# A change to a kernel

A Trainium2 kernel in raw Bass. Each change is traced through the code before it is run; then its result is given, and at the end why.

## The inputs

From the reference program:

~~~python
D_MODEL = 1024
BATCH = 1
SEQ = 256
DEPTH = 2
HG_HEADS = 4
HG_DK = 128
HG_DV = 128
HG_F = HG_HEADS * HG_DK
HG_V = HG_HEADS * HG_DV
HG_CHUNK = 64
SB_HEADS = 8
SB_DH = 64
SB_W = SB_HEADS * SB_DH
SB_BLOCK = 128
PEER_HEADS = 8
PEER_NKEYS = 128
PEER_N = PEER_NKEYS * PEER_NKEYS
PEER_DKEY = 128
PEER_TOPK = 16
PEER_TOK_BLOCK = 16
DN_ALPHA = (2.0 * DEPTH) ** 0.25
DN_BETA = (8.0 * DEPTH) ** -0.25
LN_EPS = 1e-5
RMS_EPS = 1e-6
IN_SIZES = (HG_F, HG_F, HG_V, HG_V, SB_W, SB_W, SB_W, D_MODEL, D_MODEL)
IN_WIDTH = sum(IN_SIZES)
IN_SPLITS = tuple(int(s) for s in np.cumsum(IN_SIZES)[:-1])
GRID_W = 64
CTX_LEN = 256
N_MIXERS = 2
N_HEADS = 16
N_KV_HEADS = 4
HEAD_DIM = D_MODEL // N_HEADS
GROUP = N_HEADS // N_KV_HEADS
Q_DIM = N_HEADS * HEAD_DIM
KV_DIM = N_KV_HEADS * HEAD_DIM
WINDOW = 128
BLOCK = 128
ROPE_THETA = 10000.0
ROPE_QUARTER = HEAD_DIM // 4
CONV_WIDTH = 3
D_FF = 2816
N_MOD = 9
NEG_INF = -1e30
HALF_STEP = 0.5
_drawn_inputs = setup_inputs
def setup_inputs(seed=0):
    out = dict(first_inputs(seed))
    for name, value in second_inputs(seed + 1).items():
        if name != "x":
            out[name + "_2"] = value
    return out
def setup_inputs(seed=0):
    import zlib
    import numpy as np
    out = dict(_drawn_inputs(seed))
    spreads = {}
    factors = {'b_ada': 4.563, 'lb_logits': 8.0, 'hg_norm_g': 32.316, 'attn_sink_2': 8.0}
    for name, (base, spread) in spreads.items():
        noise = np.random.default_rng([zlib.crc32(name.encode()), seed]).standard_normal(out[name].shape)
        drawn = base * np.exp(spread * noise) if base else spread * noise
        out[name] = jnp.asarray(drawn.astype(out[name].dtype))
    for name, factor in factors.items():
        out[name] = (out[name] * factor).astype(out[name].dtype)
    return out
~~~

## The kernel

This version passes the check below. Parts that the changes do not touch are left out, as marked.

~~~python
import math
from contextlib import ExitStack
import numpy as np
import concourse.bass as bass
from concourse import mybir
F32 = mybir.dt.float32
U32 = mybir.dt.uint32
F32R = mybir.dt.float32r
ALU = mybir.AluOpType
ACT = mybir.ActivationFunctionType
AX_X = mybir.AxisListType.X
P = 128
D = 1024
KC = D // P
SEQ = 256
# ... lines 16 to 23 left out
PEER_HEADS = 8
TOPK = 16
# ... lines 26 to 45 left out
        self.sem = sem
        self.base = 0
    def at(self, k):
        return self.base + k
class Steps:
    def __init__(self, eng, count):
        self.eng, self.count, self.n = eng, count, count.base
    def tick(self, ins):
        ins.then_inc(self.count.sem, 1)
        self.n += 1
        self.count.base = self.n
    def wait(self):
        self.eng.wait_ge(self.count.sem, self.n)
    def link(self, ins):
        self.tick(ins)
        self.wait()
# ... lines 62 to 88 left out
class WeightStream:
# ... lines 90 to 104 left out
    def group(self, after=0):
        at = self.now + after
# ... lines 107 to 119 left out
        at = g.starts(2 * half)
        return self.raw[:, 2 * parity + half, (c0 - at) * g.cols:(c1 - at) * g.cols]
    def load(self, sp, at, t, parity):
        g = self.groups[at]
        for half in range(2):
# ... lines 125 to 130 left out
            dst = self.raw_part(g, parity, half, c0, c1).rearrange("p (c n) -> p c n", n=g.cols)
            sp.dma_start(dst, g.source(t, c0, c1)).then_inc(self.landed[2 * parity + half], 32)
    def feed(self, sp, f=0, n=None):
# ... lines 134 to 136 left out
        done = f + 2
        if left >= 8:
            with sp.Fori(done // 2, done // 2 + left // 2) as i:
                for j in range(2):
                    self.load(sp, self.now, i * 2 + j, (g.first + j) % 2)
            done += left // 2 * 2
        for t in range(done, min(n + 2, g.n)):
            self.load(sp, self.now, t, (g.first + t) % 2)
        if n == g.n:
            self.ahead_loads(sp, self.now + 1)
    def ahead_loads(self, sp, at):
        if at < len(self.groups):
            for t in range(2):
                self.load(sp, at, t, (self.groups[at].first + t) % 2)
# ... lines 151 to 181 left out
        parity, at = g.place(j, turn)
# ... lines 183 to 204 left out
    return w[bass.ds(t, 1), :, c0:c1, :].rearrange("o p c n -> (o p) c n")
EVEN = (2, 2, 2, 2)
DOWN = (3, 3, 3, 2)
def build(nc, a, out):
    ctx = ExitStack()
    with ctx:
        _build(nc, ctx, a, out)
def _build(nc, ctx, a, out):
    def sb(name, shape, dt=F32):
        return ctx.enter_context(nc.sbuf_tensor(name, shape, dt))
    def signal(name):
        return Signal(ctx.enter_context(nc.semaphore(name)))
    raw = sb("raw", [P, 4, 2 * QUARTER])
    w_hi = sb("w_hi", [P, QUARTERS, QUARTER], F32R)
    w_lo = sb("w_lo", [P, QUARTERS, QUARTER], F32R)
    x_tok = sb("x_tok", [P, TT, D])
    z_tok = sb("z_tok", [P, TT, D])
    y_tok = sb("y_tok", [P, TT, D])
    hT_hi = sb("hT_hi", [P, KC, SEQ], F32R)
    hT_lo = sb("hT_lo", [P, KC, SEQ], F32R)
    hT = (hT_hi, hT_lo)
    ident = sb("ident", [P, P])
    tri = sb("tri", [P, P])
    before = sb("before", [P, P])
    before_neg = sb("before_neg", [P, P])
    ones = sb("ones", [P, P])
    level_mask = sb("level_mask", [P, len(LEVELS) + 1, P], U32)
    iota16 = sb("iota16", [P, TOPK])
    vcol = sb("vcol", [P, 4, P])
    cond = sb("cond", [P, KC, STRIP])
    strip_sum = sb("strip_sum", [P, 4])
    adacol = sb("adacol", [P, DEPTH, 48])
    modcol = sb("modcol", [P, DEPTH, 72, 2])
    scol = sb("scol", [P, KC])
    bcol = sb("bcol", [P, KC])
    lbcol = sb("lbcol", [P, DEPTH, 2, HG_HEADS])
    stat = sb("stat", [P, 64])
    eps = sb("eps", [P, 1])
    rows = sb("rows", [P, 3, D])
    context_kT = sb("context_kT", [P, 4, SEQ])
    context_v = sb("context_v", [P, TT, NKV * HD])
    ps = ctx.enter_context(nc.psum_tensor("ps", [P, 4, 1024], F32))
    arena, parts, side = None, None, None
    outer, inner = ExitStack(), ExitStack()
    ctx.enter_context(outer)
    ctx.enter_context(inner)
    def begin_parts(name, size, dt=F32R, side_size=0):
        nonlocal parts, side
        inner.close()
        side = None
        if side_size:
            side = inner.enter_context(nc.sbuf_tensor(f"side_{name}", [P, side_size], F32))
        parts = None
        if size:
            parts = inner.enter_context(nc.sbuf_tensor(f"parts_{name}", [P, size], dt))
    def begin_stretch(name, arena_size, parts_size, side_size=0):
        nonlocal arena
        inner.close()
        outer.close()
        arena = outer.enter_context(nc.sbuf_tensor(f"arena_{name}", [P, arena_size], F32))
        begin_parts(name, parts_size, F32R, side_size)
    def carve(*shapes, of=None):
        whole = arena if of is None else of
        at, out_ = 0, []
        for shape in shapes:
            n = math.prod(shape)
            v = whole[:, at:at + n]
            if len(shape) > 1:
                names = [f"d{i}" for i in range(len(shape))]
                v = v.rearrange(f"p ({' '.join(names)}) -> p {' '.join(names)}",
                                **{m: s for m, s in zip(names[1:], shape[1:])})
            out_.append(v)
            at += n
        assert at <= whole.shape[1], (at, whole.shape)
        return out_
    used = signal("quarters_used")
    whole_used = signal("whole_halves_used")
    hi_made = signal("quarters_rounded")
    lo_made = signal("quarters_split")
    unit_free = [signal(f"unit_free_{u}") for u in range(2)]
# ... lines 285 to 290 stand in the diff
    vec_ready = signal("vec_ready")
    act_ready = signal("act_ready")
    cols_ready = signal("cols_ready")
    halves_landed = [ctx.enter_context(nc.semaphore(f"half_landed_{k}")) for k in range(4)]
    GR = 8
    row_landed = [signal(f"rows_landed_{s}") for s in range(GR)]
    row_used = signal("row_used")
    turned = signal("turned")
    masked = signal("masked")
    expd = signal("exponentials_made")
    normalised = signal("normalised")
    summed = signal("summed")
    dots_kept = signal("dots_kept")
    tile_in_psum = signal("tile_in_psum")
    mod_rows = signal("mod_rows")
    mod_turned = signal("mod_turned")
    mod_copied = signal("mod_copied")
    weights = WeightStream(raw, w_hi, w_lo, halves_landed, hi_made, lo_made, used, whole_used)
    def w(name, l):
        return a[name][l]
    CHUNK_KV = 2 * 512
    def modulation_tiles(*ranges):
        each = [(w_, t) for w_, t0, t1 in ranges for t in range(t0, t1)]
        return len(each), lambda t, c0, c1: one_tile(*each[t], c0, c1)
    n, source = modulation_tiles((w("w_ada", 0), 0, ADA_FIRST))
    weights.add("ada0", n, EVEN, 512, source, False)
    def add_block_1(l):
        weights.add(f"in{l}", 7, EVEN, 512, columns(
            w("w_in", l), [0, 512, 2048, 2560, 1024, 1536, 3072]))
        n, source = modulation_tiles(
            (w("w_ada", l), ADA_FIRST, 12),
            (w("w_ada", 1), 0, ADA_FIRST) if l == 0 else (w("w_mod_2", 1), 0, MOD_BESIDE))
        assert n == sum(BESIDE_MIXERS[l])
        weights.add(f"beside{l}", n, EVEN, 512, source, False)
        weights.add(f"gates{l}", 4, EVEN, 512, columns(w("w_in", l), range(3584, 5632, 512)))
        up = [w("w_up_a", l), w("w_up_b", l)]
        weights.add(f"up{l}", 2, (1, 1, 1, 1), 1024, lambda t, c0, c1, up=up:
                    one_tile(up[t], 0, c0, c1))
        weights.add(f"o{l}", 2, EVEN, 512, columns(w("w_o", l), range(0, 1024, 512)))
        weights.add(f"pq{l}", 2, EVEN, 512, columns(w("w_pq", l), range(0, 1024, 512)))
    def add_ffn(name, l, k, split=True):
        gu, down_ = a["ffn_w_gu_2"][l, k], a["ffn_w_down_2"][l, k]
        weights.add(f"gu_{name}", 11, EVEN, 512,
                    lambda t, c0, c1: one_tile(gu, t, c0, c1), split)
        weights.add(f"down_{name}", 8, DOWN, 256,
                    lambda t, c0, c1: one_tile(down_, t, c0, c1), split)
    def add_conv(name, split=True):
        weights.add(f"conv_{name}", 6, EVEN, 512,
                    columns(a["conv_w_in_2"][0], range(0, 3072, 512)), split)
        weights.add(f"convout_{name}", 2, EVEN, 512,
                    columns(a["conv_w_out_2"][0], range(0, 1024, 512)), split)
    for l in range(DEPTH):
        add_block_1(l)
        at = MOD_BESIDE * l
        weights.add(f"mod{l}", 18 - at, EVEN, 512,
                    columns(w("w_mod_2", l), range(at * 512, 9216, 512)), False)
        if l == 0:
            add_ffn("z00", 0, 0, False)
            add_conv("z", False)
            add_ffn("z01", 0, 1, False)
        else:
            add_ffn("z10", 1, 0, False)
            kv = a["attn_w_qkv_2"][0, CHUNK_KV // 512]
            weights.add("kv_z", 2, EVEN, 256, lambda t, c0, c1:
                        kv[:, c0:c1, t * 256:(t + 1) * 256], False)
    add_ffn("x00", 0, 0)
    add_conv("x")
    add_ffn("x01", 0, 1)
    add_ffn("x10", 1, 0)
    weights.add("qkv", 3, EVEN, 512, columns(a["attn_w_qkv_2"][0], range(0, 1536, 512)))
    weights.add("attn_o", 2, EVEN, 512, columns(a["attn_w_o_2"][0], range(0, 1024, 512)))
    add_ffn("x11", 1, 1)
    begin_stretch("setup", 1024, 0)
    vrows = carve((4, P))[0]
    V_C, V_C2, V_CCTX, V_BADA = 0, 8, 16, 24
    V_BMOD = 0
    V_LB, V_HGG = 0, 8
    V_NG, V_CW = 16, 112
# ... lines 369 to 381 stand in the diff
            small(vrows[V_HGG:V_HGG + 8, 3, :], a["hg_norm_g"].rearrange("l (r p) -> (l r) p", p=P))
            small(vrows[V_NG:V_NG + 96, 3, :], a["norm_g_2"].rearrange("l k (r p) -> (l k r) p", p=P))
# ... lines 384 to 406 stand in the diff
            act.wait_ge(vec_ready.sem, vec_ready.at(1))
            for k, at in enumerate((V_C, V_C2, V_CCTX)):
                ins = act.activation(cond[:, :, k], vcol[:, 0, at:at + 8], ACT.Silu)
            ins.then_inc(act_ready.sem, 1)
        @block.vector
        def _(dve):
# ... lines 413 to 425 stand in the diff
            for u in range(2):
                dve.memset(stat[:, u:u + 1], 0.0).then_inc(unit_free[u].sem, 1)
            dve.memset(stat[:, 2:3], 0.0).then_inc(row_used.sem, GR)
            dve.memset(stat[:, 3:4], 0.0).then_inc(used.sem, QUARTERS)
            v.tick(dve.memset(eps[:], RMS_EPS))
            dve.memset(stat[:, 5:6], 0.0).then_inc(dots_kept.sem, 1)
    pe_done.base += 4
    vec_ready.base += 1
    act_ready.base += 1
    with nc.Block(no_gpsimd_drain=True) as block:
        @block.scalar
        def _(act):
            s = Steps(act, act_step)
            s.link(act.activation(lbcol[:, 1, 0, :], lbcol[:, 1, 0, :], ACT.Sigmoid, scale=-1.0))
        @block.vector
        def _(dve):
            dve.wait_ge(act_step.sem, act_step.base)
            for l in range(DEPTH):
                dve.tensor_scalar(lbcol[:, l, 1, :], lbcol[:, l, 0, :], -1.0, 1.0,
                                  ALU.mult, ALU.add)
    def unit_wait(eng, j, turn):
        eng.wait_ge(unit_free[j].sem, turn + unit_free[j].at(1))
    def units_used(n):
        for u in range(2):
            unit_free[u].base += (n + 1 - u) // 2
    def passes(w_parts, x_parts):
        (wh, wl), (xh, xl) = w_parts, x_parts
        return ((wh, xh), (wh, xl), (wl, xh))
    def product(pe, out_, x_slices, w_slices, weights_stay, start, stop):
        combos = passes(w_slices, x_slices) if len(w_slices) == 2 else [w_slices + x_slices]
        for n, (wv, xv) in enumerate(combos):
            stay, move = (wv, xv) if weights_stay else (xv, wv)
            mm = pe.matmul(out_, stay, move, start=start and n == 0,
                           stop=stop and n == len(combos) - 1, skip_group_check=True)
        return mm
    def project_features(pe, t, bank, x_parts, j=None, turn=None):
        g = weights.group()
        last = sum(g.chunks) - 1
        if j is None:
            j, turn = t % 2, t // 2
        for start, n, parts in weights.sections(pe, t, j, turn):
            for b in range(g.cols // P):
                for c in range(n):
                    row = start + c
                    mm = product(pe, bank(b), [x[:, row, :] for x in x_parts],
                                 [w_[:, c, b * P:(b + 1) * P] for w_ in parts], True,
                                 row == 0 and b % 2 == 0, row == last)
            weights.section_done(mm)
    def project_tokens(pe, t, place, x_parts, chunk0=0, opens=True, closes=True):
        g = weights.group()
        last = sum(g.chunks) - 1
        for start, n, parts in weights.sections(pe, t, t % 2, t // 2):
            for m in range(TT):
                for c in range(n):
                    row = start + c
                    mm = product(pe, place(m),
                                 [x[:, chunk0 + row, m * P:(m + 1) * P] for x in x_parts],
                                 [w_[:, c, :] for w_ in parts], False,
                                 opens and row == 0, closes and row == last)
            weights.section_done(mm)
    def blocks_of(unit):
        return lambda b: ps[:, unit, b * SEQ:(b + 1) * SEQ]
    def tiles_of(unit, width=512):
        return lambda m: ps[:, unit, m * 512:m * 512 + width]
    def split_ahead(act=None, dve=None, tile=None):
        if not weights.group().split:
            return
        if act is not None:
            weights.split_hi(act, weights.next_tile(*tile))
        if dve is not None:
            weights.split_lo(dve, weights.next_tile(*tile))
    def product_wait(eng, t):
        weights.wait_product(eng, t)
    def strip_products(pe, unit, start, part, chunks):
        for c in range(chunks):
            k = start + c
            at = STRIP * (k % STRIPS)
            mm = pe.matmul(ps[at:at + STRIP, unit, 0:512], cond[:, k, :], part[:, c, :],
                           start=k < STRIPS, stop=k >= KC - STRIPS, skip_group_check=True)
        return mm
    def ada_modulation(l):
        n = ADA_FIRST
        dst, bias = adacol[:, l, :], vcol[:, 0, V_BADA + 48 * l:V_BADA + 48 * (l + 1)]
# ... lines 509 to 511 left out
        with nc.Block(no_gpsimd_drain=True) as block:
# ... lines 513 to 516 left out
            def _(pe):
# ... lines 518 to 532 left out
                pe.wait_ge(tokens_loaded.sem, 32)
# ... lines 534 to 541 left out
            def _(dve):
                def tile(t, j, turn):
                    if j == 1:
                        for back in (1, 0):
# ... lines 546 to 548 left out
                            dve.tensor_tensor(dst[:, at], ps[:, 1 - back, 512:516], bias[:, at],
# ... lines 550 to 556 left out
    def modulated_features(src, scale, shift, full, gain=None):
        normed = y_tok
        with nc.Block(no_gpsimd_drain=True) as block:
            @block.tensor
            def _(pe):
                tokens = src if gain is None else normed
                for t in range(TT):
                    if gain is not None:
                        pe.wait_ge(vec_ready.sem, vec_ready.at(2 + t))
                    for c in range(KC):
                        mm = pe.transpose(ps[:, t, c * P:(c + 1) * P],
                                          tokens[:, t, c * P:(c + 1) * P], ident[:])
                    mm.then_inc(pe_done.sem, 1)
            @block.scalar
            def _(act):
# ... lines 572 to 577 left out
                for c in range(KC):
                    s_.tick(act.activation(full[:, c, 0:P], ps[:, 0, c * P:(c + 1) * P], ACT.Identity,
# ... lines 580 to 583 left out
            def _(dve):
# ... lines 585 to 587 left out
                else:
                    dve.scalar_tensor_tensor(out=scol[:], in0=scale, scalar=1.0, in1=gain,
                                             op0=ALU.add, op1=ALU.mult).then_inc(cols_ready.sem, 1)
                    for t in range(TT):
                        v.tick(dve.tensor_tensor_reduce(normed[:, t, :], src[:, t, :], src[:, t, :],
# ... lines 593 to 599 left out
                    for t in range(TT):
                        dve.tensor_scalar(normed[:, t, :], src[:, t, :], stat[:, 4 + t:5 + t], None,
# ... lines 602 to 604 left out
                for c in range(KC):
                    v.tick(dve.tensor_scalar(full[:, c, P:SEQ], ps[:, 1, c * P:(c + 1) * P],
# ... lines 607 to 610 left out
                v.tick(dve.tensor_tensor(hT_lo[:], full, hT_hi[:].bitcast(F32), ALU.subtract))
# ... lines 612 to 617 left out
    def context_norm(scale, shift, gain, full, experts, heads):
        normed = y_tok
        with nc.Block(no_gpsimd_drain=True) as block:
            fetching(block, experts, heads)
            @block.tensor
            def _(pe):
                for t in range(TT):
                    pe.wait_ge(act_ready.sem, act_ready.at(2 + t))
                    for c in range(KC):
                        mm = pe.transpose(ps[:, t, c * P:(c + 1) * P],
                                          normed[:, t, c * P:(c + 1) * P], ident[:])
                    mm.then_inc(pe_done.sem, 1)
            @block.scalar
            def _(act):
                s_ = Steps(act, act_step)
                for t in range(TT):
                    s_.link(act.activation(normed[:, t, :], z_tok[:, t, :], ACT.Square,
# ... lines 635 to 638 left out
                for t in range(TT):
                    act.activation(normed[:, t, :], z_tok[:, t, :], ACT.Copy,
# ... lines 641 to 662 left out
    def broadcast_row(pe, column, unit):
        for c in range(KC):
            mm = pe.matmul(ps[:, unit, c * P:(c + 1) * P], column(c).to_broadcast([P, P]), ident[:],
                           start=True, stop=True)
        return mm
    def input_projection(l, qa, sg, km, ia, ga, qb, kb, vb):
# ... lines 669 to 672 left out
        with nc.Block(no_gpsimd_drain=True) as block:
# ... lines 674 to 698 left out
            def _(dve):
                for t in range(n):
# ... lines 701 to 709 left out
                    else:
                        dst = flat.get(t, tokens.get(t)).rearrange("p h t -> p (h t)")
                        dve.tensor_copy(dst, ps[:, t % 2, :]).then_inc(unit_free[t % 2].sem, 1)
# ... lines 713 to 739 left out
    def hgrn(l, qa, sg, km, ia, ga, oaT, tmp, beside):
# ... lines 741 to 743 left out
        with nc.Block(no_gpsimd_drain=True) as block:
# ... lines 745 to 748 left out
            def _(pe):
# ... lines 750 to 772 left out
                for t in range(TT):
                    for h in range(HG_HEADS):
                        b = h * TT + t
                        dst = ps[:, 1, t * 512 + h * P:t * 512 + (h + 1) * P]
                        mm = pe.matmul(dst, scores[:, b * P:(b + 1) * P], ia[:, t, h * P:(h + 1) * P],
                                       start=True, stop=(t == 0))
                        if t == 1:
                            mm = pe.matmul(dst, cross[:, h * P:(h + 1) * P],
# ... lines 781 to 784 left out
                for h in range(HG_HEADS):
                    for t in range(TT):
                        mm = pe.transpose(ps[:, 0, h * SEQ + t * P:h * SEQ + (t + 1) * P],
                                          o[:, t, h * P:(h + 1) * P], ident[:])
# ... lines 789 to 806 left out
            def _(dve):
                v = Steps(dve, vec_step)
                v.tick(dve.memset(qe[:], 0.0))
                v.tick(dve.memset(ke[:], 0.0))
                v.tick(dve.memset(scores[:], 0.0))
                for h in range(HG_HEADS):
                    ins = dve.tensor_scalar(sg[:, h, :], sg[:, h, :], lbcol[:, l, 1, h:h + 1],
                                            lbcol[:, l, 0, h:h + 1], ALU.mult, ALU.add)
                    if h < HG_HEADS - 1:
                        v.tick(ins)
                v.wait()
                ins.then_inc(cols_ready.sem, 1)
                for h in range(HG_HEADS):
                    ins = dve.tensor_scalar(km[:, h, :], km[:, h, :], lbcol[:, l, 1, h:h + 1], None,
                                            ALU.mult)
                    if h < HG_HEADS - 1:
                        v.tick(ins)
                v.wait()
                ins.then_inc(vec_ready.sem, 1)
                dve.wait_ge(act_ready.sem, act_ready.at(1))
                for h in range(HG_HEADS):
                    for t in range(TT):
                        b = h * TT + t
                        v.tick(dve.tensor_tensor_scan(
# ... lines 831 to 841 left out
                for n, m in enumerate(LEVELS):
# ... lines 843 to 849 left out
                    v.tick(dve.tensor_tensor(e_hi, b_hi, mid, ALU.subtract))
# ... lines 851 to 891 left out
                for part in range(2):
                    for h in range(HG_HEADS):
                        gain = vcol[:, 3, V_HGG + 4 * l + h:V_HGG + 4 * l + h + 1]
                        src = ps[:, 0, h * SEQ:(h + 1) * SEQ]
                        if part == 0:
                            v.tick(dve.tensor_scalar(oaT[0][:, h, :], src, gain, None, ALU.mult))
                        else:
                            v.tick(dve.scalar_tensor_tensor(
                                out=oaT[1][:, h, :], in0=src, scalar=gain,
# ... lines 901 to 907 left out
    def stick_breaking(qb, kb, vb, obT, tmp, beside):
        Y, L, S = tmp
# ... lines 910 to 919 left out
        with nc.Block(no_gpsimd_drain=True) as block:
# ... lines 921 to 925 left out
            def _(pe):
                for g in range(groups):
# ... lines 928 to 948 left out
                    for n in range(4):
                        h = 4 * g + n
                        dst = ps[64 * (h % 2):64 * (h % 2) + 64, 0, (n // 2) * SEQ:(n // 2 + 1) * SEQ]
                        pe.matmul(dst, vb[:, 0, h * 64:(h + 1) * 64], S[:, n, 0:SEQ],
                                  start=True, stop=False, skip_group_check=True)
                        mm = pe.matmul(dst[:, P:SEQ], vb[:, 1, h * 64:(h + 1) * 64], S[:, n, SEQ:W_],
# ... lines 955 to 979 left out
            def _(dve):
# ... lines 981 to 1001 left out
                for _, _, dst, bias in beside.targets:
                    v.tick(dve.tensor_tensor(dst, dst, bias.unsqueeze(2).to_broadcast(dst.shape),
# ... lines 1004 to 1009 left out
    def merge(l, oaT, obT, gates):
        weights.begin(f"up{l}")
        with nc.Block(no_gpsimd_drain=True) as block:
# ... lines 1013 to 1016 left out
            def _(pe):
                for k, src in enumerate((oaT, obT)):
                    project_features(pe, k, lambda b, k=k: ps[:, 2 * k + b // 4,
                                                              b % 4 * SEQ:(b % 4 + 1) * SEQ], src)
# ... lines 1021 to 1027 left out
            def _(dve):
# ... lines 1029 to 1037 left out
                v.tick(dve.tensor_tensor(hT_lo[:], gates[:, 0:KC, :], hT_hi[:].bitcast(F32),
# ... lines 1039 to 1042 left out
    def residual_norm(dve, act_, v, pieces, gate, gain, shift):
        for t, c0, part in pieces:
            cols = slice(c0, c0 + 512)
            v.link(dve.tensor_tensor(y_tok[:, t, cols], part, gate[:, cols], ALU.mult))
            v.link(dve.scalar_tensor_tensor(out=x_tok[:, t, cols], in0=x_tok[:, t, cols],
                                            scalar=DN_ALPHA, in1=y_tok[:, t, cols],
                                            op0=ALU.mult, op1=ALU.add))
        for t in range(TT):
            for k in range(2):
                v.link(dve.bn_stats(stat[:, 16 + 12 * t + 6 * k:22 + 12 * t + 6 * k],
                                    x_tok[:, t, k * 512:(k + 1) * 512]))
# ... lines 1054 to 1059 left out
        for t in range(TT):
            v.link(dve.tensor_scalar(x_tok[:, t, :], x_tok[:, t, :], stat[:, 2 * t:2 * t + 1],
                                     stat[:, 8 + t:9 + t], ALU.subtract, ALU.mult))
            v.link(dve.tensor_tensor(x_tok[:, t, :], x_tok[:, t, :], gain, ALU.mult))
            v.tick(dve.tensor_tensor(x_tok[:, t, :], x_tok[:, t, :], shift, ALU.add))
    def load_rows(sp, l, k):
        sp.dma_start(rows[:, 1, :], a["ln_g"][l, k:k + 1, :].to_broadcast([P, D])) \
          .then_inc(loaded.sem, 16)
        sp.dma_start(rows[:, 2, :], a["ln_b"][l, k:k + 1, :].to_broadcast([P, D])) \
          .then_inc(loaded.sem, 16)
    def output_projection(l):
        weights.begin(f"o{l}")
        with nc.Block(no_gpsimd_drain=True) as block:
# ... lines 1073 to 1090 left out
            def _(dve):
# ... lines 1092 to 1095 left out
                dve.wait_ge(loaded.sem, loaded.at(32))
# ... lines 1097 to 1100 left out
        loaded.base += 32
# ... lines 1102 to 1105 left out
    def peer_queries(l, hf_tok, pqT, keys, keysT, sc):
        weights.begin(f"pq{l}")
        with nc.Block(no_gpsimd_drain=True) as block:
            @block.sync
            def _(sp):
                for half in range(2):
                    sp.dma_start(keys[:, :, half * 64:(half + 1) * 64],
                                 a["sub_keys"][l, half].rearrange("h n d -> n h d")) \
                      .then_inc(loaded.sem, 16)
                weights.feed(sp)
            @block.tensor
            def _(pe):
# ... lines 1118 to 1121 left out
                pe.wait_ge(loaded.sem, loaded.at(32))
                pe.wait_ge(act_ready.sem, act_ready.at(1))
                for h in range(PEER_HEADS):
                    mm = pe.transpose(ps[:, 2, h * P:(h + 1) * P], keys[:, h, :], ident[:])
# ... lines 1126 to 1138 left out
            def _(act):
# ... lines 1140 to 1144 left out
                for t in range(2):
                    ins = act.copy(pqT[:, 4 * t:4 * t + 4, :].rearrange("p b t -> p (b t)"),
                                   ps[:, t, :])
                    if t:
                        ins.then_inc(act_ready.sem, 1)
# ... lines 1150 to 1158 left out
            def _(dve):
# ... lines 1160 to 1163 left out
                for t in range(TT):
                    v.link(dve.tensor_tensor(hf_tok[:, t, :], x_tok[:, t, :], rows[:, 0, :], ALU.mult))
                    v.link(dve.tensor_tensor(hf_tok[:, t, :], hf_tok[:, t, :], rows[:, 1, :], ALU.add))
        loaded.base += 32
# ... lines 1168 to 1170 left out
    class SideModulation:
        def __init__(self, targets):
            self.targets = targets
            self.each = [(first, dst[:, 4 * t:4 * t + 4, :]) for n, first, dst, _ in targets
                         for t in range(n)]
            self.first, self.tiles = 0, 0
        def target(self, t):
            first, dst = self.each[self.first + t]
            picks = strip_sum[:, first:first + dst.shape[2]]
            return picks, dst, dst.shape[2], side[:, t % 2 * 512:(t % 2 + 1) * 512]
# ... lines 1181 to 1203 left out
        def copy_columns(self, act, t):
            act.wait_ge(mod_turned.sem, mod_turned.at(t + 1))
            _, dst, k, _ = self.target(t)
            act.copy(dst, ps[:, 2 + t % 2, 512:512 + 4 * k].rearrange("p (b k) -> p b k", k=k)) \
# ... lines 1208 to 1260 left out
    def peer_select(l, sc, best, bestf, cand, pos, p12, eq, sel, index, gate):
        tall = eq[:, 0, 0:PEER_HEADS * TOPK].rearrange("p (h k) -> p h k", k=TOPK)
        def top16(dve, v, values, idx, scores):
# ... lines 1264 to 1267 left out
            v.tick(dve.max_index(idx[:, 8:16], values[:, 8:16], scores))
# ... lines 1269 to 1272 left out
        with nc.Block(no_gpsimd_drain=True) as block:
# ... lines 1274 to 1286 left out
            def _(dve):
                v = Steps(dve, vec_step)
                for t in range(TT):
# ... lines 1290 to 1296 left out
                    v.tick(dve.tensor_tensor(
# ... lines 1298 to 1343 left out
                dst, bias = modcol[:, l, 72 - 4 * tiles:], vcol[:, 1 + l, V_BMOD + 72 - 4 * tiles:V_BMOD + 72]
                v.tick(dve.tensor_tensor(dst, dst, bias.unsqueeze(2).to_broadcast([P, 4 * tiles, 2]),
# ... lines 1346 to 1354 left out
    class Experts:
        def __init__(self, l, hf_tok, index, gate, grow, acts, small):
# ... lines 1357 to 1360 left out
            self.cell = small[:, 32:48]
            self.done, self.fetched = 0, 0
        def fetch(self, gp, heads):
            end = HEADS * TOPK
            upto = min(end, (self.done + heads) * TOPK + GR)
# ... lines 1366 to 1375 left out
        def enter_tile(self, dve, q):
# ... lines 1377 to 1379 left out
            if not up:
                ins = dve.tensor_copy(self.tile, self.hf_tok[:, t, :])
            else:
# ... lines 1383 to 1386 left out
                ins = dve.memset(self.tile, 0.0)
            ins.then_inc(tile_in_psum.sem, 1)
            dve.wait_ge(tile_in_psum.sem, tile_in_psum.at(n + 1))
        def use(self, dve, head, first, last, turn=0):
            q = self.done + head
# ... lines 1392 to 1417 left out
        def end_phase(self, heads):
            self.done += heads
        def alone(self, heads):
            with nc.Block(no_gpsimd_drain=True) as block:
                fetching(block, self, heads)
                @block.vector
                def _(dve):
                    head = 0
                    while head < heads:
                        n = min(heads - head, PEER_HEADS - (self.done + head) % PEER_HEADS)
                        if (self.done + head) % PEER_HEADS == 0:
                            self.enter_tile(dve, self.done + head)
# ... lines 1430 to 1433 left out
        def weigh(self):
            assert self.done == HEADS // 2
# ... lines 1436 to 1446 left out
        def end(self):
            assert self.done == HEADS
# ... lines 1449 to 1458 left out
    def peer_end(l, y):
        ahead = weights.first_tile(weights.group())
        with nc.Block(no_gpsimd_drain=True) as block:
# ... lines 1462 to 1475 left out
            def _(dve):
                v = Steps(dve, vec_step)
                dve.wait_ge(act_ready.sem, act_ready.at(1))
                dve.wait_ge(loaded.sem, loaded.at(32))
# ... lines 1480 to 1484 left out
        loaded.base += 32
# ... lines 1486 to 1488 left out
    def gate_up(name, h, hff, silu, prod, experts=None, heads=0):
        weights.begin(f"gu_{name}")
        split = weights.group().split
        with nc.Block(no_gpsimd_drain=True) as block:
# ... lines 1493 to 1512 left out
            def _(dve):
                v = Steps(dve, vec_step)
                start = v.n
                def tile(t, j, turn):
# ... lines 1517 to 1524 left out
                    else:
# ... lines 1526 to 1530 left out
                        v.tick(dve.tensor_tensor(hff[1][:, at], prod[:, j, :],
# ... lines 1532 to 1550 left out
    def add_and_norm(tok, parts_y, scale, shift, gain, full):
        normed = y_tok
        with nc.Block(no_gpsimd_drain=True) as block:
            @block.tensor
            def _(pe):
                for t in range(TT):
                    pe.wait_ge(vec_ready.sem, vec_ready.at(4 + t))
                    for c in range(KC):
                        mm = pe.transpose(ps[:, t, c * P:(c + 1) * P],
                                          normed[:, t, c * P:(c + 1) * P], ident[:])
                    mm.then_inc(pe_done.sem, 1)
            @block.scalar
            def _(act):
# ... lines 1564 to 1567 left out
                for t in range(TT):
                    act.wait_ge(vec_ready.sem, vec_ready.at(2 + t))
                    s_.link(act.activation(rows[:, 1 + t, :], tok[:, t, :], ACT.Square,
# ... lines 1571 to 1575 left out
                for c in range(KC):
                    s_.tick(act.activation(full[:, c, 0:P], ps[:, 0, c * P:(c + 1) * P], ACT.Identity,
# ... lines 1578 to 1581 left out
            def _(dve):
# ... lines 1583 to 1589 left out
                for t in range(TT):
# ... lines 1591 to 1593 left out
                    dve.tensor_tensor(tok[:, t, :], tok[:, t, :], y_tok[:, t, :], ALU.add) \
                       .then_inc(vec_ready.sem, 1)
                for t in range(TT):
                    dve.wait_ge(act_ready.sem, act_ready.at(2 + t))
                    v.link(dve.reciprocal(stat[:, 12 + t:13 + t], stat[:, 10 + t:11 + t]))
                    dve.tensor_scalar(normed[:, t, :], tok[:, t, :], stat[:, 12 + t:13 + t], None,
# ... lines 1600 to 1602 left out
                for c in range(KC):
                    v.tick(dve.tensor_scalar(full[:, c, P:SEQ], ps[:, 1, c * P:(c + 1) * P],
# ... lines 1605 to 1608 left out
                v.tick(dve.tensor_tensor(hT_lo[:], full, hT_hi[:].bitcast(F32), ALU.subtract))
# ... lines 1610 to 1613 left out
    def down(name, hff, experts=None, heads=0, row=None):
        weights.begin(f"down_{name}")
        width = 256
        def copy_group(eng, t):
            g = t // 2
            product_wait(eng, t)
            src = ps[:, g % 2, :].rearrange("p (t n) -> p t n", t=TT)[:, :, 0:width]
            copy_ = eng.copy if experts is not None else eng.tensor_copy
            copy_(y_tok[:, :, g * width:(g + 1) * width], src).then_inc(unit_free[g % 2].sem, 1)
# ... lines 1623 to 1707 left out
    def context_add(parts_y, experts, heads):
        with nc.Block(no_gpsimd_drain=True) as block:
# ... lines 1710 to 1716 left out
            def _(dve):
# ... lines 1718 to 1722 left out
                for t in range(TT):
# ... lines 1724 to 1726 left out
                    v.tick(dve.tensor_tensor(z_tok[:, t, :], z_tok[:, t, :], y_tok[:, t, :], ALU.add))
# ... lines 1728 to 1732 left out
    def add_normed(tok, gate, gain, weight):
        junk = rows[:, 1:3, :]
        with nc.Block(no_gpsimd_drain=True) as block:
            @block.vector
            def _(dve):
# ... lines 1738 to 1740 left out
                for t in range(TT):
                    v.tick(dve.tensor_tensor_reduce(junk[:, t, :], y_tok[:, t, :], y_tok[:, t, :],
# ... lines 1743 to 1749 left out
                for t in range(TT):
# ... lines 1751 to 1753 left out
                    v.link(dve.tensor_tensor(tok[:, t, :], tok[:, t, :], y_tok[:, t, :], ALU.add))
# ... lines 1755 to 1768 left out
    def gain_cols(l, k):
        at = V_NG + (l * 6 + k) * KC
        return vcol[:, 3, at:at + KC]
    def norm_in(l, k, gain):
        (full,) = carve((KC, SEQ))
        modulated_features(x_tok, mod_cols(l, k + 1, 0), lambda c: modcol[:, l, k * KC + c, 0:1],
# ... lines 1775 to 1778 left out
    def enter(before, l, k, gain):
        if before is None:
            norm_in(l, k, gain)
        else:
            (full,) = carve((KC, SEQ))
            add_and_norm(x_tok, before, mod_cols(l, k + 1, 0),
                         lambda c: modcol[:, l, k * KC + c, 0:1], gain_cols(l, gain), full)
    def ffn(name, before, l, k, gain, last=False):
# ... lines 1787 to 1792 left out
        if last:
            down(name, hff)
            add_normed(x_tok, *row)
# ... lines 1796 to 1805 left out
    def conv_projection(name, h, b_gate, u, up, experts=None, heads=0):
        weights.begin(f"conv_{name}")
        with nc.Block(no_gpsimd_drain=True) as block:
# ... lines 1809 to 1833 left out
            def _(dve):
                v = Steps(dve, vec_step)
                v.tick(dve.memset(up[:, :, 0:1], 0.0))
                v.tick(dve.memset(up[:, :, SEQ + 1:SEQ + 2], 0.0))
                for t in range(6):
# ... lines 1839 to 1844 left out
                    src = ps[:, t % 2, :].rearrange("p (b t) -> p b t", t=SEQ)
                    if t < 2:
                        dve.tensor_copy(b_gate[:, 4 * t:4 * t + 4, :], src).then_inc(unit_free[t % 2].sem, 1)
                    else:
                        at = slice(4 * (t - 4), 4 * (t - 3))
                        dve.tensor_tensor(up[:, at, 1:SEQ + 1], u[:, at, :], src, ALU.mult) \
# ... lines 1851 to 1855 left out
    def conv_taps(b_gate, up, y, h=None, experts=None, heads=0):
        with nc.Block(no_gpsimd_drain=True) as block:
            fetching(block, experts, heads)
            @block.vector
            def _(dve):
                v = Steps(dve, vec_step)
                def tap(k, c):
                    if k == 2:
                        return vcol[:, 1, 72 + c:73 + c]
                    at = V_CW + k * KC + c
                    return vcol[:, 3, at:at + 1]
                for c in range(KC):
                    v.tick(dve.tensor_scalar(y[:, c, :], up[:, c, 0:SEQ], tap(0, c), None, ALU.mult))
                for k in (1, 2):
                    v.wait()
                    for c in range(KC):
                        v.tick(dve.scalar_tensor_tensor(
# ... lines 1873 to 1875 left out
                if h is not None:
                    v.tick(dve.tensor_tensor(h, y, b_gate, ALU.mult))
# ... lines 1878 to 1882 left out
                v.tick(dve.tensor_tensor(hT_lo[:], y, hT_hi[:].bitcast(F32), ALU.subtract))
# ... lines 1884 to 1910 left out
    def rotate(dve, v, t, heads, out_, src, cos, sin, tmp):
        s5 = src.rearrange("p h (a two q) -> p h a two q", a=2, two=2)
# ... lines 1913 to 1922 left out
    def context_keys(h, kz, vz, kzT, experts, heads):
        weights.begin("kv_z")
        with nc.Block(no_gpsimd_drain=True) as block:
# ... lines 1926 to 1930 left out
            def _(pe):
# ... lines 1932 to 1934 left out
                for c in range(4):
                    for t in range(TT):
                        mm = pe.transpose(ps[:, 1, c * SEQ + t * P:c * SEQ + (t + 1) * P],
                                          kz[:, t, 2 * c:2 * c + 2, :], ident[:])
# ... lines 1939 to 1961 left out
    def copy_keys(dve, v, dst, head0, src):
        for t in range(TT):
            k4 = src[:, t, 0:256].rearrange("p (h d) -> p h d", d=HD)
            v.tick(dve.tensor_copy(dst[:, t, head0:head0 + 4, :], k4))
            pairs = src[:, t, 0:256].rearrange("p (c two d) -> p c two d", two=2, d=HD)
            out4 = dst[:, t, head0 + 4:head0 + 8, :].rearrange("p (c two) d -> p c two d", two=2)
            for e in range(2):
                v.tick(dve.tensor_copy(out4[:, :, e, :], pairs[:, :, 1 - e, :]))
        v.wait()
    def queries_and_keys(qk, rot, vx, qkT, cos, sin, tmp):
        heads = NQ + 2 * NKV
        weights.begin("qkv")
        with nc.Block(no_gpsimd_drain=True) as block:
            @block.sync
            def _(sp):
                sp.dma_start(cos, a["k_cos"]).then_inc(loaded.sem, 16)
                sp.dma_start(sin, a["k_sin"]).then_inc(loaded.sem, 16)
                weights.feed(sp)
            @block.tensor
            def _(pe):
# ... lines 1982 to 1984 left out
                for u in range(3):
                    for c in range(4):
                        for t in range(TT):
                            h = 8 * u + 2 * c
                            mm = pe.transpose(ps[:, u, c * SEQ + t * P:c * SEQ + (t + 1) * P],
                                              rot[:, t, h:h + 2, :], ident[:])
                    mm.then_inc(pe_done.sem, 1)
            @block.scalar
            def _(act):
                for k in range(2):
                    split_ahead(act=act, tile=(k, k, 0))
                    product_wait(act, k)
                    for t in range(TT):
                        ins = act.activation(qk[:, t, 8 * k:8 * k + 8, :],
# ... lines 1999 to 2001 left out
                ins.then_inc(act_ready.sem, 1)
# ... lines 2003 to 2007 left out
            def _(dve):
# ... lines 2009 to 2012 left out
                src = ps[:, 2, :].rearrange("p (t n) -> p t n", t=TT)
                copy_keys(dve, v, qk, NQ, src)
                v.tick(dve.tensor_copy(vx, src[:, :, 256:512]))
                dve.wait_ge(act_ready.sem, act_ready.at(1))
                dve.wait_ge(loaded.sem, loaded.at(32))
# ... lines 2018 to 2020 left out
        loaded.base += 32
# ... lines 2022 to 2025 left out
    def window_attention(qkT, kzT, vx, vz, s, pT, band, sink):
        with nc.Block(no_gpsimd_drain=True) as block:
            @block.sync
            def _(sp):
                sp.dma_start(band, a["k_band"]).then_inc(loaded.sem, 16)
                sp.dma_start(sink, a["attn_sink_2"].to_broadcast([P, NQ])).then_inc(loaded.sem, 16)
            @block.tensor
            def _(pe):
# ... lines 2034 to 2049 left out
                for h in range(NQ):
# ... lines 2051 to 2053 left out
                    for c in range(4):
                        for t in range(TT):
                            mm = pe.transpose(ps[:, 2, c * SEQ + t * P:c * SEQ + (t + 1) * P],
                                              s[:, h % 3, t, c * P:(c + 1) * P], ident[:])
# ... lines 2058 to 2062 left out
                    dst = ps[64 * (h % 2):64 * (h % 2) + 64, 3,
                             (h % 8 // 2) * SEQ:(h % 8 // 2 + 1) * SEQ]
                    for c in range(4):
                        values = (vx if c < 2 else vz)[:, c % 2, kv * HD:(kv + 1) * HD]
                        mm = pe.matmul(dst, values, pT[:, c, :], start=(c == 0), stop=(c == 3),
# ... lines 2068 to 2090 left out
            def _(dve):
                v = Steps(dve, vec_step)
                dve.wait_ge(loaded.sem, loaded.at(32))
# ... lines 2094 to 2123 left out
        loaded.base += 32
# ... lines 2125 to 2131 left out
    for l in range(DEPTH):
# ... lines 2133 to 2137 left out
        modulated_features(x_tok, adacol[:, l, 8:16], lambda c: adacol[:, l, c:c + 1],
# ... lines 2139 to 2144 left out
        at = 4 * ADA_FIRST
        beside = SideModulation([
            (12 - ADA_FIRST, 0, adacol[:, l, at:48].unsqueeze(2),
             vcol[:, 0, V_BADA + 48 * l + at:V_BADA + 48 * (l + 1)]),
            (ADA_FIRST, 0, adacol[:, 1, 0:at].unsqueeze(2), vcol[:, 0, V_BADA + 48:V_BADA + 48 + at])
            if l == 0 else
            (MOD_BESIDE, 1, modcol[:, 1, 0:4 * MOD_BESIDE],
             vcol[:, 2, V_BMOD:V_BMOD + 4 * MOD_BESIDE])])
# ... lines 2153 to 2164 left out
        hf_tok, index, gate, small, rest = carve((TT, D), (TT, PEER_HEADS, TOPK),
                                                 (TT, PEER_HEADS, TOPK), (128,), (8576,))
        modulated_features(x_tok, adacol[:, l, 32:40], lambda c: adacol[:, l, 24 + c:25 + c],
# ... lines 2168 to 2186 left out
        experts = Experts(l, hf_tok, flat_index, gate, grow, acts, small)
# ... lines 2188 to 2191 left out
        else:
# ... lines 2193 to 2196 left out
            experts.alone(HEADS // 2 - experts.done)
            experts.weigh()
        experts.alone(HEADS - experts.done)
# ... lines 2200 to 2214 left out
    with nc.Block(no_gpsimd_drain=True) as block:
        @block.sync
        def _(sp):
            sp.dma_start(out[0].rearrange("(t p) d -> p t d", p=P), x_tok[:]).then_inc(stored.sem, 16)
            sp.wait_ge(stored.sem, 16)
def constants():
# ... lines 2221 to 2224 left out
    tok = np.arange(SEQ)
    grid_w, quarter = 64, HD // 4
    freq = (np.float32(10000.0) ** (-np.arange(quarter, dtype=np.float32) / np.float32(quarter)))
    ang = np.stack([(tok // grid_w).astype(np.float32)[:, None] * freq,
                    (tok % grid_w).astype(np.float32)[:, None] * freq], axis=1)
# ... lines 2230 to 2232 left out
    q = tok.reshape(TT, P).T
    band[:, :, 0:SEQ] = np.where(np.abs(tok[None, None, :] - q[:, :, None]) <= 128, 0.0, NEG)
    f = np.float32
    return {
        "k_ident": (s == t).astype(f),
# ... lines 2238 to 2265 left out
_INS = ["x", "c", "w_ada", "b_ada", "w_in", "lb_logits", "hg_norm_g", "w_up_a", "w_up_b", "w_o",
        "w_pq", "sub_keys", "peer_u", "peer_v", "ln_g", "ln_b", "c_2", "ctx_2", "c_ctx_2",
# ... lines 2268 to 2283 left out
~~~

## The check

Each version is built for the chip and then run in the instruction-level simulator with its race detector on. The run must end, and the outputs must be finite and agree with the reference within bounds. A version can fail by a data race, a semaphore race, a deadlock, NaN or inf, wrong values, a read of memory that it has not written, or a refusal by the build. The simulator fills memory that was never written with NaN and refuses most reads of bytes that still belong to an earlier tile.

## Change 1, to the kernel above

~~~diff
--- before.py
+++ after.py
@@ -285,6 +285,7 @@
     vec_step = signal("vec_step")
     act_step = signal("act_step")
     loaded = signal("loaded")
+    first_loaded = signal("condition_and_identity_loaded")
     tokens_loaded = signal("tokens_loaded")
     stored = signal("stored")
     pe_done = signal("pe_done")
@@ -369,13 +370,19 @@
     with nc.Block(no_gpsimd_drain=True) as block:
         @block.sync
         def _(sp):
+            done = first_loaded
             def small(dst, src):
-                sp.dma_start(dst, src).then_inc(loaded.sem, 16)
-                loaded.base += 16
+                sp.dma_start(dst, src).then_inc(done.sem, 16)
+                done.base += 16
             small(vrows[V_C:V_C + 8, 0, :], a["c"].rearrange("a (r p) -> (a r) p", p=P))
             small(vrows[V_C2:V_C2 + 8, 0, :], a["c_2"].rearrange("a (r p) -> (a r) p", p=P))
             small(vrows[V_CCTX:V_CCTX + 8, 0, :], a["c_ctx_2"].rearrange("(r p) -> r p", p=P))
             small(vrows[V_BADA:V_BADA + 96, 0, :], a["b_ada"].rearrange("l (r p) -> (l r) p", p=P))
+            small(ident[:], a["k_ident"])
+            weights.ahead_loads(sp, 0)
+            done = loaded
+            sp.dma_start(x_tok[:], a["x"][0].rearrange("(t p) d -> p t d", p=P)) \
+              .then_inc(tokens_loaded.sem, 16)
             for l in range(DEPTH):
                 small(vrows[0:72, 1 + l, :], a["b_mod_2"][l].rearrange("(r p) -> r p", p=P))
             small(vrows[V_LB:V_LB + 8, 3, :], a["lb_logits"].rearrange("l (r p) -> (l r) p", p=P))
@@ -384,23 +391,22 @@
             cw = a["conv_w_2"][0].rearrange("k (r p) -> (k r) p", p=P)
             small(vrows[V_CW:V_CW + 16, 3, :], cw[0:16, :])
             small(vrows[72:80, 1, :], cw[16:24, :])
-            small(ident[:], a["k_ident"])
             small(tri[:], a["k_tri"])
             small(before[:], a["k_before"])
             small(before_neg[:], a["k_before_neg"])
             small(level_mask[:], a["k_levels"])
             small(iota16[:], a["k_iota16"])
             small(strip_sum[:], a["k_strip_sum"])
-            weights.ahead_loads(sp, 0)
-            for tok, src in ((x_tok, a["x"]), (z_tok, a["ctx_2"])):
-                sp.dma_start(tok[:], src[0].rearrange("(t p) d -> p t d", p=P)) \
-                  .then_inc(tokens_loaded.sem, 16)
+            sp.dma_start(z_tok[:], a["ctx_2"][0].rearrange("(t p) d -> p t d", p=P)) \
+              .then_inc(tokens_loaded.sem, 16)
         group_rows = (120, 80, 72, 128)
         @block.tensor
         def _(pe):
-            pe.wait_ge(loaded.sem, loaded.base)
+            pe.wait_ge(first_loaded.sem, first_loaded.base)
             for g, n in enumerate(group_rows):
-                pe.transpose(ps[:, 0, g * P:g * P + n], vrows[0:n, g, :], ident[0:n, 0:n]) \
+                if g == 1:
+                    pe.wait_ge(loaded.sem, loaded.base)
+                pe.transpose(ps[:, min(g, 1), g * P:g * P + n], vrows[0:n, g, :], ident[0:n, 0:n]) \
                     .then_inc(pe_done.sem, 1)
         @block.scalar
         def _(act):
@@ -413,13 +419,13 @@
             v = Steps(dve, vec_step)
             v.tick(dve.memset(ones[:], 1.0))
             v.link(dve.memset(cond[:], 0.0))
-            dve.wait_ge(pe_done.sem, pe_done.at(4))
             for g, n in enumerate(group_rows):
-                ins = dve.tensor_copy(vcol[:, g, 0:n], ps[:, 0, g * P:g * P + n])
-                if g < 3:
-                    v.tick(ins)
-            ins.then_inc(vec_ready.sem, 1)
-            dve.wait_ge(vec_ready.sem, vec_ready.at(1))
+                dve.wait_ge(pe_done.sem, pe_done.at(4 if g else 1))
+                ins = dve.tensor_copy(vcol[:, g, 0:n], ps[:, min(g, 1), g * P:g * P + n])
+                if g == 0:
+                    ins.then_inc(vec_ready.sem, 1)
+                else:
+                    v.link(ins)
             v.tick(dve.memset(lbcol[:, 0, 0, :], 0.0))
             v.link(dve.tensor_tensor(lbcol[:, 1, 0, :], vcol[:, 3, V_LB:V_LB + 4],
                                      vcol[:, 3, V_LB + 4:V_LB + 8], ALU.subtract))
~~~

### Trace

1. The hunks, in order.
 - Hunk 1: adds the semaphore `first_loaded`.
 - Hunk 2: `small` increments whatever `done` names, first `first_loaded`, later `loaded`. It moves the `ident` load up, `weights.ahead_loads(sp, 0)` (raw, `half_landed_k`) up, and the `x_tok` load up.
 - Hunk 3: drops the old `ident` load, the old `ahead_loads` and the two-token loop; `z_tok` goes last. PE waits `first_loaded`, then `loaded` at g == 1. Transposes of g = 1..3 go to `ps[:, 1, ...]`.
 - Hunk 4: DVE waits `pe_done` at 1 for g = 0 and at 4 for the rest; `vec_ready` moves from the g = 3 copy to the g = 0 copy; g = 1..3 are linked on `vec_step`; DVE's own wait on `vec_ready` is gone.

2. Python binding. `small` reads `done` as a free variable of the enclosing function at each call. `done.base += 16` stores an attribute and does not rebind the name, so there is no unbound local. `done = loaded` in the enclosing function is seen by later calls. Calls before the switch: `c`, `c_2`, `c_ctx_2`, `b_ada`, `ident`, five in all, so `first_loaded.base` = 80 and the semaphore ends at 80.

3. Calls after the switch: two `b_mod_2`, `lb_logits`, `hg_norm_g`, `norm_g_2`, two of `cw`, then `tri`, `before`, `before_neg`, `level_mask`, `iota16`, `strip_sum`. That is 13, so `loaded.base` rises by 208 and the semaphore receives 208. The earlier kernel used 18 × 16 = 288. Later waits are of the form `loaded.at(32)`, relative to base, so they shift with it.

4. Does PE read the bases after they are counted? The sync body stands above the tensor body, and the earlier `pe.wait_ge(loaded.sem, loaded.base)` depended on the same order of evaluation. Were the base still 0, the old transposes would have read unwritten rows, so the passing kernel shows that the sync body runs first. PE thus waits for 80 and then 208.

5. Can these DMA waits be met by the wrong completions? The DMA page of the Trainium skill warns that several DMAs on one semaphore fill a partial count in mixed order. Here 80 is the whole of `first_loaded` and 208 the whole of `loaded` so far, and no other DMA increments them before the block ends. Each wait means that everything landed. `tokens_loaded` still gets 16 + 16, and the printed wait is for 32, again the whole.

6. g = 0 on PE: reads `vrows[0:120, 0, :]` and `ident[0:120, 0:120]`. Rows 0..7, 8..15, 16..23 and 24..119 are the four loads, all under `first_loaded`, with `ident` the fifth. DMAs still in flight write `vrows[..., 1..3, :]`, other bytes of the free dimension. No unwritten byte is read and there is no overlap.

7. g = 1: rows 0..71 from `b_mod_2[0]` and 72..79 from `cw[16:24]`. g = 2: 72 rows. g = 3: 0..7, 8..15, 16..111, 112..127. All come under `loaded` = 208, which PE waits for before g = 1 and so before g = 2 and 3 on the same queue.

8. PSUM. `ps` is `[P, 4, 1024]` F32, so a unit is 4096 bytes, two banks. g = 0 writes unit 0, columns 0..119, bank 0. g = 1..3 write unit 1, columns 128..207, 256..327, 384..511, all in bank 2. DVE's copy of g = 0 may run while PE transposes g = 1, the overlap that the bank-collision rule of the Trainium skill's PSUM page forbids within a bank and quadrant. Here it is bank 0 against bank 2. DVE reads bank 2 only after `pe_done.at(4)`, when PE has finished. The copy uses the same `min(g, 1)` index, so each read finds its own columns. Successive transposes in bank 2 overwrite disjoint columns, and a start flag clears bits, not data.

9. `pe_done`: PE increments once per transpose, 4 in all, completing in order. A wait at 1 is met by g = 0. `pe_done.base += 4` agrees.

10. ACT waits `vec_ready.at(1)`, now the g = 0 copy. It reads `vcol[:, 0, 0:8]`, `[8:16]`, `[16:24]`, all within the 120 columns of that copy. It writes `cond`, whose memset was `v.link`ed before DVE reached that copy, so memset, copy, increment, ACT are ordered. DVE meanwhile writes `vcol[:, 1..3, :]`, disjoint from ACT's reads. The single increment matches `vec_ready.base += 1`.

11. What did the removed DVE wait protect? The `lbcol` subtraction reads `vcol[:, 3, ...]`, the g = 3 copy. That copy is now `v.link`, which ticks and waits on `vec_step` before DVE proceeds. `vec_step` gains three ticks here as before, and `Steps` keeps the base in step. Nothing later in this DVE body reads the g = 0 copy.

12. Queue order: could the moved `ahead_loads` close a cycle? SP must now pass it before issuing the 13 loads; PE needs those before g = 1; DVE needs `pe_done` 4 before the memsets that give credits to `unit_free`, `row_used`, `used` and `dots_kept`. If `load` waited on `used`, SP would hang. The deciding lines 125 to 130 of `load` are left out. The printed evidence: the `used` credit is `QUARTERS`, the size of `w_hi`/`w_lo`, the buffers that splitters fill, while `load` writes `raw`, whose release counters `whole_used` and `lo_made` get no initial credit in this block. A first tile of group 0, with nothing earlier in `raw`, therefore cannot be waiting for such a counter to rise, or the earlier kernel would have stuck too. The printed lines show no wait on the credited `used`; this remains the one open place.

13. Moved writes: `raw` and `x_tok` are fresh `sb` tensors with no earlier accessor, so landing sooner meets no reader. The `z_tok` load still goes last. The moved DMAs write nothing that `vrows` in the arena shares.

14. Block end. `tri`, `before`, `level_mask` and the others are covered by PE's wait for 208, and `ident` by the wait for 80, before PE leaves the block. The bookkeeping memsets after `lbcol` are unchanged. One more semaphore makes a few dozen, out of the 256 on the core, of which some are reserved.

15. Weighing: every count balances, and no certain fault appears. The riskiest new access is DVE's read of `ps[:, 0, 0:120]` while PE transposes, closed by `min(g, 1)` placing the rest in bank 2 and by `pe_done.at(1)`. The residual risk is an unseen wait in `load` on `used`, which would give a deadlock. The forecast is that the version passes.

Verdict before the run: it passes the check (chance of passing: 89 in 100).

### Result

The version passed the check. It also gave the right result on a Trainium2 chip.

## Why change 1 passed

A near version failed with a data race:

~~~text
PsumBankConflict: PSUM bank conflict (core 0): PE WRITE(ps) and the earlier DVE READ(ps) both use PSUM bank 0, partitions 0-31, and nothing orders them: the earlier instruction is DVE instruction #3 and engine PE is only synchronized with DVE instructions through #0.
Prior Instruction I-96 : DVE TensorCopy wait:S[pe_done]>=1 out=[dt.float32@vcol_set:[[512, 128], [1, 120]]] in=[dt.float32@ps_set:[[4096, 128], [1, 120]]]  update:S[vec_ready]++1
[cut]
~~~

From that version to this one:

~~~diff
--- before.py
+++ after.py
@@ -407,5 +407,5 @@
                 if g == 1:
                     pe.wait_ge(loaded.sem, loaded.base)
-                pe.transpose(ps[:, 0, g * P:g * P + n], vrows[0:n, g, :], ident[0:n, 0:n]) \
+                pe.transpose(ps[:, min(g, 1), g * P:g * P + n], vrows[0:n, g, :], ident[0:n, 0:n]) \
                     .then_inc(pe_done.sem, 1)
         @block.scalar
@@ -421,6 +421,6 @@
             v.link(dve.memset(cond[:], 0.0))
             for g, n in enumerate(group_rows):
-                dve.wait_ge(pe_done.sem, pe_done.at(g + 1))
-                ins = dve.tensor_copy(vcol[:, g, 0:n], ps[:, 0, g * P:g * P + n])
+                dve.wait_ge(pe_done.sem, pe_done.at(4 if g else 1))
+                ins = dve.tensor_copy(vcol[:, g, 0:n], ps[:, min(g, 1), g * P:g * P + n])
                 if g == 0:
                     ins.then_inc(vec_ready.sem, 1)
~~~

The delicate place is the first DVE copy. It is now released by `pe_done.at(1)`, while PE still has three transposes to run, and PE waits on no semaphore that follows the copy. Its wait for `loaded` orders DMA before g = 1 but says nothing about DVE. `min(g, 1)` keeps this right. `ps` gives each unit 4096 bytes, two 2 KiB banks, so g = 0 uses bank 0 and g = 1 to 3, at columns 128 to 511 of unit 1, use bank 2. DVE reads bank 2 only after `pe_done.at(4)`, when all four transposes have completed.

The near version wrote every group to `ps[:, 0, ...]`. The message names the DVE copy of 120 columns, waiting for `pe_done` >= 1, and an unordered PE write in bank 0. The PE instruction is not named; it is likely the g = 1 transpose. Disjoint columns do not help: the PSUM skill page forbids two engines in one bank and quadrant at once, and the message names bank 0 and partitions 0-31, without regard to columns. Its per-group wait `pe_done.at(g + 1)` left the same exposure for the g = 1 and g = 2 copies. Before the change, a single `pe_done.at(4)` ahead of every copy protected the shared bank. The chip run of this version was also right; the near version's chip behaviour is not run.

The trace in hindsight. The forecast was right. Step 8 decided it: it placed g = 0 in bank 0 and the rest in bank 2, and tied the bank 2 reads to `pe_done.at(4)`. Step 9's count of four increments supports it. Recounted: 5 loads give 80, 13 give 208, 18 gave 288, and `vec_step` still takes three ticks for the copies. Step 12 rested on the left-out lines of `load` and stayed open; the pass shows that SP does not hang on the moved `weights.ahead_loads(sp, 0)`. Step 4 inferred from the passing kernel that the sync body is evaluated first, and the pass agrees with it.

To carry over. When a PSUM copy is released before the producing engine has finished all its writes, compute the bank and quadrant of each remaining write and each early read; disjoint columns in one bank and quadrant need either an ordering wait or a different bank or quadrant.
